# A change to a kernel

A Trainium2 kernel in raw Bass. Each change is traced through the code before it is run; then its result is given, and at the end why.

## The inputs

From the reference program:

~~~python
D_MODEL = 4096
BATCH = 1
SEQ = 256
DEPTH = 1
HEAD_DIM = 128
Q_BLOCK = 128
SUPER_LEN = 1024
ROPE_THETA = 10000.0
NORM_EPS = 1e-6
SB_HEADS = 4
DSA_HEADS = 4
DSA_KV_HEADS = 1
DSA_IDX_HEADS = 4
DSA_IDX_DIM = 64
DSA_TOPK = 256
NSA_HEADS = 4
NSA_KV_HEADS = 1
NSA_CMP_LEN = 32
NSA_CMP_STRIDE = 16
NSA_SLC_LEN = 32
NSA_N_SEL = 8
NSA_WINDOW = 512
NSA_FORCED_SCORE = 1e4
DIL_PATTERNS = ((128, 1), (512, 4), (2048, 16))
DIL_GROUPS = len(DIL_PATTERNS)
DIL_HEADS_PER_GROUP = 2
DIL_MAX_WINDOW = max(w for w, _ in DIL_PATTERNS)
N_BRANCHES = 4
GATE_RANK = 256
PEER_HEADS = 8
PEER_N_KEYS = 64
PEER_EXPERTS = PEER_N_KEYS ** 2
PEER_KEY_DIM = 128
PEER_TOPK = 16
SB_W = SB_HEADS * HEAD_DIM
DSA_Q_W = DSA_HEADS * HEAD_DIM
DSA_KV_W = DSA_KV_HEADS * HEAD_DIM
DSA_IQ_W = DSA_IDX_HEADS * DSA_IDX_DIM
NSA_Q_W = NSA_HEADS * HEAD_DIM
NSA_KV_W = NSA_KV_HEADS * HEAD_DIM
DIL_Q_W = DIL_GROUPS * DIL_HEADS_PER_GROUP * HEAD_DIM
DIL_KV_W = DIL_HEADS_PER_GROUP * HEAD_DIM
def setup_inputs(seed: int = 0) -> dict:
    key = jax.random.key(seed)
    ks = jax.random.split(key, 16)
    def nrm(k, shape, scale):
        return jax.random.normal(k, shape, jnp.float32) * scale
    return {
        'x': nrm(ks[0], (BATCH, SEQ, D_MODEL), 1.0),
        'norm_mix': 1.0 + nrm(ks[1], (DEPTH, D_MODEL), 0.02),
        'w_in': nrm(ks[2], (DEPTH, D_MODEL, IN_WIDTH), D_MODEL ** -0.5),
        'qk_gain': 1.0 + nrm(ks[3], (DEPTH, N_QK_GAINS, HEAD_DIM), 0.02),
        'nsa_pe': nrm(ks[4], (DEPTH, 2, NSA_CMP_LEN, HEAD_DIM), 0.1),
        'nsa_w1': nrm(ks[5], (DEPTH, 2, NSA_CMP_LEN, HEAD_DIM, HEAD_DIM), (NSA_CMP_LEN * HEAD_DIM) ** -0.5),
        'nsa_w2': nrm(ks[6], (DEPTH, 2, HEAD_DIM, HEAD_DIM), HEAD_DIM ** -0.5),
        'gate_down': nrm(ks[7], (DEPTH, D_MODEL, GATE_RANK), D_MODEL ** -0.5),
        'gate_up': nrm(ks[8], (DEPTH, N_BRANCHES, GATE_RANK, D_MODEL), GATE_RANK ** -0.5),
        'w_branch': nrm(ks[9], (DEPTH, BRANCH_WIDTH, D_MODEL), SB_W ** -0.5),
        'w_out': nrm(ks[10], (DEPTH, D_MODEL, D_MODEL), D_MODEL ** -0.5),
        'norm_ffn': 1.0 + nrm(ks[11], (DEPTH, D_MODEL), 0.02),
        'peer_wq': nrm(ks[12], (DEPTH, D_MODEL, PEER_HEADS * PEER_KEY_DIM), D_MODEL ** -0.5),
        'peer_subkeys': nrm(ks[13], (DEPTH, PEER_HEADS, 2, PEER_N_KEYS, PEER_KEY_DIM // 2), (PEER_KEY_DIM // 2) ** -0.5),
        'peer_u': nrm(ks[14], (DEPTH, PEER_EXPERTS, D_MODEL), D_MODEL ** -0.5),
        'peer_v': nrm(ks[15], (DEPTH, PEER_EXPERTS, D_MODEL), (PEER_HEADS * PEER_TOPK) ** -0.5),
    }
def setup_inputs(seed=0):
    import zlib
    import numpy as np
    out = dict(_drawn_inputs(seed))
    spreads = {}
    factors = {'norm_mix': 3.2, 'qk_gain': 8.0, 'nsa_pe': 3.708, 'norm_ffn': 23.199}
    for name, (base, spread) in spreads.items():
        noise = np.random.default_rng([zlib.crc32(name.encode()), seed]).standard_normal(out[name].shape)
        drawn = base * np.exp(spread * noise) if base else spread * noise
        out[name] = __import__('jax').numpy.asarray(drawn.astype(out[name].dtype))
    for name, factor in factors.items():
        out[name] = (out[name] * factor).astype(out[name].dtype)
    return out
~~~

## The kernel

This version passes the check below. Parts that the changes do not touch are left out, as marked.

~~~python
import numpy as np
import concourse.bass as bass
from concourse import mybir
F32 = mybir.dt.float32
F32R = mybir.dt.float32r
BF16 = mybir.dt.bfloat16
U32 = mybir.dt.uint32
ALU = mybir.AluOpType
ACT = mybir.ActivationFunctionType
AX = mybir.AxisListType.X
P = 128
S = 256
NT = S // P
D = 4096
KT = D // P
HD = 128
EPS = 1e-6
SCALE = HD ** -0.5
NEG = -1e38
TAKEN = -3e38
TINY = float(np.finfo(np.float32).tiny)
B_Q, B_K, B_KC, B_IQ, B_IK, B_IW, B_CG, B_VC, B_V = 0, 512, 640, 768, 1024, 1088, 1092, 1104, 1232
C_Q, C_VS, C_VW = 1360, 2128, 2256
D_Q, D_V = 2384, 3408
Z_COL = 3664
A_Q, A_V = 3920, 4944
NCOL = 5456
NG1 = 11
W1C = NCOL // NG1
assert NG1 * W1C == NCOL and W1C <= 512
SKEW = 512 - W1C
FIRST = NCOL - (NG1 - 1) * 512
def in_cols(g):
    return slice(max(FIRST + 512 * (g - 1), 0), FIRST + 512 * g)
def in_width(g):
    return 512 if g else FIRST
HEADS = {
    "b": (B_Q, 6, 5, ((0, 4, 0), (4, 5, 1))),
    "c": (C_Q, 6, 6, ((0, 4, 2), (4, 5, 4), (5, 6, 5))),
    "d": (D_Q, 8, 8, ((0, 6, 6), (6, 8, 7))),
}
OUT_COL = {"b": B_Q, "c": C_Q, "d": D_Q, "a": A_Q}
RING = 4
LEAD = RING - 1
CPG = KT // 2
GRP = D // 512
MERGE = ("b", "c", "d", "a")
MIX_K = {"b": 4, "c": 4, "d": 2, "a": 4}
CH_MIX = NG1 * CPG
MIX_CH, _c = {}, CH_MIX
for _b in MERGE:
    MIX_CH[_b] = _c
    _c += GRP * (1 + MIX_K[_b] // 2)
CH_OUT = _c
CH_WQ = CH_OUT + GRP * CPG
CH_U = CH_WQ + 2 * CPG
CH_V = CH_U + GRP * CPG
CH_END = CH_V + GRP * CPG
GN_MIX = NG1
GN_OUT = GN_MIX + 2 * 4 * GRP
GN_WQ = GN_OUT + GRP
GN_U = GN_WQ + 2
GN_V = GN_U + GRP
CH_F = CH_V + 2 * CPG
PAIRS = GRP // 2
FAST = (0, 2, 4, 6, 8, 10)
NF = len(FAST)
NCMP = (S - 32) // 16 + 1
PH, PK = 8, 16
KB = 1024
NX2 = 24
HOT = 8
ROUNDS = S // HOT
B_READY, C_READY, D_READY, A_READY = 51, 83, 131, 179
NORM_AT = {"b": 52, "c": 91, "d": 132}
NORM_STEP = {"b": 1, "c": 2, "d": 2}
TURNS = [(52, 0, "i", (0,)), (53, 1, "i", (1,)), (54, 2, "i", (2,)),
         (61, 2, "b", (5, 6)), (62, 3, "b", (0, 1)), (64, 2, "b", (2, 3)), (65, 3, "b", (4,)),
         (104, 3, "c", (0, 1)), (106, 2, "c", (2, 3)), (107, 3, "c", (4, 5)),
         (144, 2, "d", (0, 1)), (146, 2, "d", (2, 3)), (148, 2, "d", (4, 5)), (150, 2, "d", (6, 7)),
         (182, 0, "a", (0, 1)), (183, 1, "a", (2, 3)), (184, 2, "a", (4, 5)), (185, 3, "a", (6, 7))]
Z_TURN = 152
INDEX_AT = (57, 64)
INDEX_READ = (61, 70)
CMP_PART = (0, 1, 2, 3, 4, 5, 6, 7, 14, 15, 12, 13, 8, 9, 10, 11)
CMP_LOAD = {30: "a", 32: "b", 34: "c", 46: "d"}
CMP_SPLIT = [33 + 2 * k if k < 8 else 72 + 2 * (k - 8) for k in range(16)]
CMP_B = 66
CMP_HID = (69, 70, 83, 91)
CMP_OUT = 95
PASSES = [("b", 0, 0), ("b", 1, 0),
          ("c", 0, 1), ("c", 0, 2), ("c", 0, 0), ("c", 1, 1), ("c", 1, 2), ("c", 1, 0),
          ("d", 0, 0), ("d", 1, 0)]
PASS_AT = (75, 82, 110, 117, 124, 131, 138, 145, 157, 165)
STICK_Z, STICK_SUM, STICK_V = (189, 205), (201, 218), (213, 225)
STICK_ABS, STICK_EXP, STICK_LN, STICK_EXPS, STICK_HI = (192, 208), (195, 210), (198, 213), (210, 222), (216, 228)
STICK_MASK, STICK_ARG, STICK_W_AT, STICK_LO = (200, 215), (204, 221), (212, 224), (218, 229)
CONST_AT = 22
WARM = 13
ROWS_AT, SQUARES_X, FIRST_OUT = (18, 20, 23, 25), (22, 24, 27, 29), 31
SQUARES_H = (CH_WQ + 5, CH_WQ + 8, CH_WQ + 10, CH_WQ + 13)
ROW_WIDTHS = ((0, 1, 16), (1, 2, 8), (3, 4, 4), (7, 8, 2), (15, 1, 1))
NPAIR = sum(n * w for _, n, w in ROW_WIDTHS)
UNITS = 4
STEPS = 5 * UNITS + 1
TURN_Q, COPY_Q, SCORE_K, COPY_K = 2, 6, 6, 10
RANK_AT = CH_WQ + CPG + COPY_K + 1
SOFTMAX_AT = RANK_AT + (NT * PH // UNITS) * STEPS
PICKS_TURN = SOFTMAX_AT + 1
SCATTER_AT = PICKS_TURN + LEAD + 2
ROUND_AT = {SCATTER_AT + n + n // 11: n for n in range(ROUNDS)}
PUT_END = max(ROUND_AT) + LEAD + 1
WEIGH_AT = {max(PUT_END + 2 + q, CH_V + CPG // 2 + 3 + q - 14 if q >= 14 else 0): q for q in range(CPG)}
WMAT_LO_AT = {max(PUT_END + 4 + q, CH_V + q - 1) if q >= 4 else PUT_END + 4 + q: q for q in range(CPG)}
assert len(WEIGH_AT) == len(WMAT_LO_AT) == CPG and PUT_END + 4 < CH_V
def key_count(br, h, part):
    return NCMP if (br, part) == ("c", 0) else (h + 1) * P
STICK_W = S + S - P
def raw_parts(m4):
    one, two = CPG // RING, CH_MIX // RING
    return m4 + 1 + (min(max(m4 + 1 - one, 0), two - one) if isinstance(m4, int) else two - one)
def chunk_width(s):
    return in_width(s // CPG) if s < CH_MIX else 512
def fast_count(m, kp):
    return (m - 1) * NF + FAST.index(kp)
def first_part(br, part):
    return br != "c" or part == 1
def last_part(br, part):
    return br != "c" or part == 0
def build(nc, io):
    base = (nc.sbuf_base + 31) // 32 * 32
    XT0 = base
    RG0 = XT0 + 64 * KB
    MG0 = RG0 + 12 * RING * KB
    CN0 = MG0 + 32 * KB
    def at(name, shape, dt, off):
        return nc.alloc_sbuf_tensor_at(name, shape, dt, offset=off)
    cursor = [CN0]
    def const(name, shape, dt=F32):
        t = at(name, shape, dt, cursor[0])
        cursor[0] += (int(np.prod(shape[1:])) * 4 + 31) // 32 * 32
        assert cursor[0] <= nc.sbuf_usable_end, name
        return t
    xt_hi = at("xt_hi", [P, KT, S], F32R, XT0)
    xt_lo = at("xt_lo", [P, KT, S], F32R, XT0 + 32 * KB)
    w_raw = at("w_raw", [P, RING, 1024], F32, RG0)
    w_hi = at("w_hi", [P, RING, 1024], F32R, RG0 + 4 * RING * KB)
    w_lo = at("w_lo", [P, RING, 1024], F32R, RG0 + 8 * RING * KB)
    xt_raw = at("xt_raw", [P, KT, S], F32, MG0)
    rows = at("rows", [P, NT, D], F32, MG0)
    feat = {"c": at("feat_c", [P, 6, S], F32, MG0), "b": at("feat_b", [P, 7, S], F32, MG0 + 8 * KB),
            "d": at("feat_d", [P, 8, S], F32, MG0 + 8 * KB), "a": at("feat_a", [P, 8, S], F32, XT0),
            "i": at("idx_t", [P, 3, S], F32, MG0 + 16 * KB)}
    probs_of = [at(f"probs{h}", [P, 6, (h + 1) * P], F32, MG0 + 16 * KB) for h in range(NT)]
    probs_t = at("probs_t", [P, 2, 4, P], F32, MG0 + 22 * KB)
    sel_mask = at("sel_mask", [P, NT, S], F32, MG0 + 26 * KB)
    idx_tmp = at("idx_tmp", [P, S], F32, MG0 + 28 * KB)
    idx_sum = at("idx_sum", [P, S], F32, MG0 + 29 * KB)
    rope_tmp = at("rope_tmp", [P, 8 * HD], F32, MG0 + 28 * KB)
    ident = const("ident", [P, P])
    g_mix = const("g_mix", [P, KT])
    g_ffn = const("g_ffn", [P, KT])
    small = const("small", [P, 320])
    PJ0 = cursor[0]
    proj = const("proj", [P, NT, NCOL])
    row = NCOL * 4
    def over(name, shape, col):
        first = PJ0 + col * 4 // 512 * 512
        second = PJ0 + (row + col * 4 + (0 if col else 511)) // 512 * 512
        return at(name + "_hi", shape, F32R, first), at(name + "_lo", shape, F32R, second)
    warm = at("warm", [P, 5 * P], BF16, PJ0)
    ot = {b: over("ot_" + b, [P, NT, MIX_K[b], P], OUT_COL[b]) for b in MERGE}
    zt = over("zt", [P, NT, 2, P], D_Q + 512)
    tail0 = cursor[0]
    mix_rows = at("mix_rows", [P, 4, 4, NT, 32], F32, PJ0 + row)
    mix_blk = [at(f"mix_blk{i}", [P, 4, 256], F32, PJ0 + 4 * i * KB) for i in range(2)]
    mix_t = [at(f"mix_t{i}", [P, 4, 2, 2, NT, 32], F32, (PJ0 + row + 4 * KB, tail0 + 8 * KB)[i]) for i in range(2)]
    mix_d = [nc.dram_tensor(f"mix_blocks{i}", (4, 32, 4, 256), F32, kind="Internal").ap() for i in range(2)]
    causal = const("causal", [P, NT, S])
    cmp_bp = at("cmp_bp", [P, 2, 32, 3, NCMP], BF16, cursor[0])
    cmp_zero = at("cmp_zero", [P, P], BF16, cursor[0] + 2 * 32 * 3 * NCMP * 2)
    dil = const("dil", [P, NT, 3, S])
    gate = at("gate", [P, 2, NT, 512], F32, tail0)
    rope = const("rope", [P, 3, NT, 64])
    gains = const("gains", [P, 8, HD])
    cmp_mask = const("cmp_mask", [P, NT, NCMP])
    pe_t = const("pe_t", [P, 2, 32])
    cmp_w2 = const("cmp_w2", [P, 2, P])
    cmp_b = const("cmp_b", [P, 2, 32, NCMP])
    cmp_h = const("cmp_h", [P, 2, NCMP])
    def cmp_at(i):
        if i >= 14:
            return PJ0 + (i - 14) * row + in_cols(4).start * 4
        return MG0 + 2 * KB * (i - (8 if 8 <= i < 12 else 1 if i >= 12 else 0))
    cmp_in = {i: at(f"cmp_in{i}", [P, 4 * n, P], F32, cmp_at(i))
              for i, n in ((0, 4), (4, 4), (12, 2), (14, 1), (15, 1), (8, 4))}
    cmp_raw = [cmp_in[f][:, 4 * (i - f):4 * (i - f) + 4, :] for i in range(16)
               for f in (max(f for f in cmp_in if f <= i),)]
    cmp_pc = [at(f"cmp_pc{i}", [P, 3, 4, P], BF16, PJ0 + i // 4 * row + in_cols(5).start * 4 + i % 4 * 3 * KB)
              for i in range(8)]
    k_cmp = at("k_cmp", [NCMP, HD], F32, MG0 + 6 * KB)
    v_cmp = at("v_cmp", [NCMP, HD], F32, MG0 + 6 * KB + 512)
    k_sq = at("k_sq", [NCMP, HD], F32, MG0 + 7 * KB)
    kt_cmp = at("kt_cmp", [P, NCMP], F32, MG0 + 7 * KB + 512)
    stick_z = [at(f"stick_z{u}", [P, 2, STICK_W], F32, XT0 + (8 + 12 * u) * KB) for u in range(2)]
    stick_e = [at(f"stick_e{u}", [P, 2, STICK_W], F32, XT0 + (12 + 12 * u) * KB) for u in range(2)]
    stick_l = [at(f"stick_l{u}", [P, 2, STICK_W], F32, XT0 + (16 + 12 * u) * KB) for u in range(2)]
    strict = at("strict", [P, STICK_W], F32, XT0 + 32 * KB)
    tri = at("tri", [P, 2, P], F32, XT0 + 34 * KB)
    x2_hi = at("x2_hi", [P, NX2, S], F32R, PJ0)
    x2_lo = at("x2_lo", [P, NX2, S], F32R, PJ0 + NX2 * KB)
    x3_hi = at("x3_hi", [P, KT - NX2, S], F32R, XT0 + 40 * KB)
    x3_lo = at("x3_lo", [P, KT - NX2, S], F32R, XT0 + 48 * KB)
    cursor[0] = PJ0 + 2 * NX2 * KB
    key_v = const("key_v", [P, NT, PH, 2, PK])
    key_i = const("key_i", [P, NT, PH, 2, PK], U32)
    pair_v = const("pair_v", [P, NT, PH, PK])
    pair_i = const("pair_i", [P, NT, PH, PK], U32)
    picks = const("picks", [P, NT, 3, PH, PK])
    cand = const("cand", [P, UNITS, NPAIR])
    key_w = const("key_w", [P, 2, NPAIR])
    key_f = const("key_f", [P, UNITS, 2, PK])
    key_d = const("key_d", [P, UNITS, PK])
    pair_n = const("pair_n", [P, UNITS, PK], U32)
    pair_m = const("pair_m", [P, UNITS, PK], U32)
    pair_f = const("pair_f", [P, 2, UNITS, PK])
    row_at = const("row_at", [P, PK])
    fifteen = const("fifteen", [P, UNITS, PK], U32)
    iotas = const("iotas", [P, P])
    iota_h = const("iota_h", [P, P], BF16)
    square = at("square", [P, D], F32, XT0)
    peer_q = at("peer_q", [P, NT, PH * HD], F32, XT0)
    peer_qt = at("peer_qt", [P, PH, S], F32, XT0 + 8 * KB)
    subkeys = at("subkeys", [P, PH, P], F32, XT0 + 16 * KB)
    act_t = at("act_t", [P, KT // 2, 4, 2, NT, 32], F32, XT0)
    key_s = at("key_s", [P, NT, PH, 2, 64], F32, XT0 + 32 * KB)
    act_rows = at("act_rows", [P, 4, 4, NT, 32], F32, XT0 + 56 * KB)
    act_blk = at("act_blk", [P, 4, 256], F32, XT0 + 60 * KB)
    act_d = nc.dram_tensor("act_blocks", (4, 32, 4, 256), F32, kind="Internal").ap()
    T0 = PJ0 + 2 * NX2 * KB
    row_blk = at("row_blk", [P, 4, 256], F32, T0)
    row_t = at("row_t", [P, 4, 2, 2, NT, 32], F32, T0 + 4 * KB)
    row_rows = at("row_rows", [P, 4, 4, NT, 32], F32, T0 + 8 * KB)
    row_d = nc.dram_tensor("row_blocks", (4, 32, 4, 256), F32, kind="Internal").ap()
    kmaj = at("kmaj", [P, 2, S, 2], BF16, T0)
    gate_p = at("gate_p", [P, S, 3, 2], BF16, T0 + 2 * KB)
    hot_q = at("hot_q", [P, 3, HOT, 3, 32], BF16, T0 + 5 * KB)
    hot_1 = at("hot_1", [P, HOT, 32], BF16, T0 + 10 * KB)
    hot_c = [at(f"hot_c{i}", [P, HOT, P], BF16, XT0 + (32 + 2 * i) * KB) for i in range(3)]
    gate_r = at("gate_r", [P, 2, S], F32, XT0 + 38 * KB)
    look = at("look", [P, UNITS, PK, PK], F32, XT0 + 28 * KB)
    wmat = at("wmat", [P, KT, S], F32, MG0)
    h_rows = at("h_rows", [P, NT, D], F32, PJ0)
    s_raw = at("s_raw", [P, 4, NF, P], F32, PJ0 + 32 * KB)
    s_hi = at("s_hi", [P, 4, NF, P], F32R, MG0)
    s_lo = at("s_lo", [P, 4, NF, P], F32R, MG0 + 2 * NF * KB)
    t_raw = at("t_raw", [P, 2, 2, 512], F32, PJ0 + 32 * KB)
    t_hi = at("t_hi", [P, 2, 2, 512], F32R, PJ0 + 40 * KB)
    t_lo = at("t_lo", [P, 2, 2, 512], F32R, PJ0 + 48 * KB)
    sums = [at(f"sums{i}", [P, 512], F32, MG0 + (28 + 2 * i) * KB) for i in range(2)]
    assert 4 * NF <= 28 and PJ0 + 56 * KB <= nc.sbuf_usable_end
    used = [0]
    def piece(n, parts=P):
        used[0] += n
        return small[0:parts, used[0] - n:used[0]]
    rstd_x, ms_x, ms_h, rstd_h = piece(2), piece(4), piece(4), piece(2)
# ... lines 267 to 272 left out
    acc = nc.alloc_psum_tensor("acc", [P, 2, NT, 512], F32)
    side = nc.alloc_psum_tensor("side", [P, 4, 512], F32)
    def sems(*names):
        return [nc.alloc_semaphore(n) for n in names]
    raw_loaded = sems(*(f"raw_loaded{i}" for i in range(RING)))
    hi_ready, lo_ready, chunk_used = sems("hi_ready", "lo_ready", "chunk_used")
# ... lines 279 to 285 left out
    cmp_loaded = {n: nc.alloc_semaphore("cmp_loaded_" + n) for n in "abcd"}
# ... lines 287 to 314 left out
    t_made, t_hi_done, t_lo_done, t_used = sems("t_made", "t_hi_done", "t_lo_done", "t_used")
    half_done, pure_free, block_free, last_stored = sems("half_done", "pure_free", "block_free", "last_stored")
    gates_hi = nc.alloc_semaphore("gates_hi")
    h_stored, h_loaded, gates_put = sems("h_stored", "h_loaded", "gates_put")
    hot_c_ready, hot_q_ready, scattered = sems("hot_c_ready", "hot_q_ready", "scattered")
    wmat_ready, wmat_hi, wmat_lo = sems("wmat_ready", "wmat_hi", "wmat_lo")
    dve_chain, act_chain, pool_chain = sems("dve_chain", "act_chain", "pool_chain")
    def chain(eng, own):
        count = [0]
        def then(instruction):
            count[0] += 1
            instruction.then_inc(own, 1)
            eng.wait_ge(own, count[0])
        return then
    def put_part(n, g):
        return side[:, n % 2, :].rearrange("p (t g q) -> p g q t", g=2, q=32)[:, g]
    def pair_bank(i):
        return (GN_V + i) % 2
    def tile_rows(h):
        return slice(h * P, (h + 1) * P)
    def flat(ap):
        return ap.rearrange("p a b -> p (a b)")
    def by_block(tile):
        return tile.rearrange("p (h a j) -> p h a j", h=NT, a=4)
    def h_tile(k):
        if k < NX2:
            return x2_hi[:, k, :], x2_lo[:, k, :]
        return x3_hi[:, k - NX2, :], x3_lo[:, k - NX2, :]
    def row_part(q, j):
        return row_t[:, :, q % 2, j].rearrange("p a h j -> p h a j")
    def cmp_sums(w):
        return side[:, 2, 384 * w:384 * w + 5 * NCMP]
    def evacuated(eng, group):
        eng.wait_ge(bank_free[group % 2], group // 2 + 1)
        if group:
            eng.wait_ge(bank_free[(group - 1) % 2], (group - 1) // 2 + 1)
    def mix_place(slot):
        for b in MERGE:
            per = 1 + MIX_K[b] // 2
            if MIX_CH[b] <= slot < MIX_CH[b] + GRP * per:
                return b, (slot - MIX_CH[b]) // per, (slot - MIX_CH[b]) % per
    def mix_end(b, n):
        return MIX_CH[b] + (n + 1) * (1 + MIX_K[b] // 2) - 1
    MIX_OUT = {mix_end(b, n) + LEAD: (b, n) for b in MERGE for n in range(GRP)}
    GATE_OUT = {MIX_CH[b] + n * (1 + MIX_K[b] // 2) + LEAD: (b, n) for b in MERGE for n in range(GRP)}
    OUT_OUT = {CH_OUT + (n + 1) * CPG + LEAD: n for n in range(GRP)}
    MIX_BLOCK = {mix_end("a", n) + LEAD + 1: n for n in range(GRP)}
    MIX_STORE = {mix_end("a", n) + LEAD + 5 + i: (n, (2 * i, 2 * i + 1)) for n in range(GRP) for i in range(2)}
    MIX_LOAD = {mix_end("a", n) + LEAD + 8: n for n in range(GRP)}
    MIX_HI = {mix_end("a", n) + LEAD + 8: n for n in range(GRP)}
    ROW_HI = {}
# ... lines 366 to 369 left out
    BLOCK = LEAD + 1
    MOVE_OUT = (BLOCK + 2, BLOCK + 3)
    MOVE_IN = BLOCK + 5
    with nc.Block() as block:
        @block.sync
        def _(sp):
            def load(src, slot, width, used_by=None):
                if used_by is not None:
                    sp.wait_ge(lo_ready, used_by)
                sp.dma_start(w_raw[:, slot, 0:width], src).then_inc(raw_loaded[slot], 16)
            def load_xt(c):
                sp.dma_start(xt_raw[:, 2 * c:2 * c + 2, :], io["xt"][:, 2 * c:2 * c + 2, :]).then_inc(xt_loaded[c], 16)
# ... lines 382 to 385 left out
            def in_tile(chunk, cols):
                return io["w_in"][bass.ds(chunk, 1)].rearrange("a p (j n) -> (a p) j n", j=2)[:, :, cols]
# ... lines 388 to 414 left out
            def stream(first, last):
                with sp.Fori((first - CH_MIX) // RING, (last - CH_MIX) // RING) as g:
                    for c in range(RING):
                        load(io["stream"][bass.ds(g * RING + c, 1)].rearrange("a p n -> (a p) n"), c, 1024,
                             g * RING + (CH_MIX + c - RING + 1))
# ... lines 420 to 454 left out
        def _(pe):
# ... lines 456 to 489 left out
            def warm_up():
                pe.wait_ge(warm_ready, 1)
                for _ in range(WARM):
                    pe.matmul(side[:, 0, :], warm[:, 0:P], warm[:, P:5 * P], start=True, stop=True)
# ... lines 494 to 514 left out
            def xt(k, h):
                return xt_hi[:, k, tile_rows(h)], xt_lo[:, k, tile_rows(h)]
            def x2(k, h):
                if k < NX2:
                    return x2_hi[:, k, tile_rows(h)], x2_lo[:, k, tile_rows(h)]
                return x3_hi[:, k - NX2, tile_rows(h)], x3_lo[:, k - NX2, tile_rows(h)]
            def by_tile(pair):
                return lambda k, h: (pair[0][:, h, k, :], pair[1][:, h, k, :])
            def bank(parity, uses):
                if not (isinstance(uses, int) and uses == 0):
                    pe.wait_ge(bank_free[parity], uses)
# ... lines 526 to 590 left out
            def cmp_second():
                pe.wait_ge(cmp_act, 1)
                for w in range(2):
                    mm = pe.matmul(side[0:NCMP, 2, 128 * (w + 1):128 * (w + 2)], cmp_h[:, w, :], cmp_w2[:, w, :],
                                   start=True, stop=True)
                mm.then_inc(cmp_out, 1)
            def cmp_turn():
                pe.wait_ge(cmp_normed, 1)
                pe.transpose(side[:, 2, 64:64 + NCMP], k_cmp[:], ident[0:NCMP, 0:NCMP]).then_inc(cmp_turned, 1)
# ... lines 600 to 801 left out
            def group_one():
                bank((GN_V + 1) % 2, (GN_V + 1) // 2)
                for s in range(CH_V + CPG, CH_F):
                    c = s - CH_V - CPG
                    products((GN_V + 1) % 2, s, s % RING, xt, 2 * c, 512, c == 0, c == CPG - 1)
            def thrice(o, pair, moving, j, start, stop):
                pe.matmul(o, pair[0], moving[0][j], start=start, stop=False)
                pe.matmul(o, pair[1], moving[0][j], start=False, stop=False)
                return pe.matmul(o, pair[0], moving[1][j], start=False, stop=stop)
            def ring(slot):
                return [[w[:, slot, j * 512:(j + 1) * 512] for j in range(2)] for w in (w_hi, w_lo)]
            def wait_block(m, i, h):
                if m > 1:
                    pe.wait_ge(block_free, 4 * (m - 2) + 2 * i + h + 1)
                elif h == 0:
                    bank(pair_bank(i), (GN_V + 2 + i) // 2)
            def fast_products(m, kp):
                n, a = fast_count(m, kp), CH_F + (m - 1) * 2 * CPG + 2 * kp
                first, last = kp == FAST[0], kp == FAST[-1]
                wa, wb = ring(a % RING), ring((a + 1) % RING)
                q = FAST.index(kp)
                s_tile = [(s_hi[:, i, q, :], s_lo[:, i, q, :]) for i in range(4)]
                t = [[w[:, i // 2, i % 2, :] for i in range(4)] for w in (t_hi, t_lo)]
# ... lines 825 to 850 left out
                if first and m > 1:
                    pe.wait_ge(pure_free, m - 1)
                if first and m == 1:
                    pe.wait_ge(gates_put, ROUNDS)
# ... lines 855 to 892 left out
            for m in range(1, PAIRS):
                for kp in range(CPG):
                    if kp in FAST:
                        fast_products(m, kp)
                    else:
                        plain_products(m, kp)
        @block.scalar
        def _(act):
# ... lines 901 to 903 left out
            def hi(chunk, slot, width, m4):
                act.wait_ge(raw_loaded[slot], raw_parts(m4) * 16)
                if not (isinstance(chunk, int) and chunk < RING):
                    act.wait_ge(chunk_used, chunk - (RING - 1))
                nc.scalar.activation(w_hi[:, slot, 0:width], w_raw[:, slot, 0:width], ACT.Copy).then_inc(hi_ready, 1)
# ... lines 909 to 938 left out
            def z_hi():
                act.wait_ge(z_turned, 1)
                nc.scalar.activation(zt[0][:].rearrange("p a b c -> p (a b c)"), side[:, 2, :], ACT.Copy)\
                    .then_inc(z_hi_done, 1)
            def nsa_gates():
                evacuated(act, 2)
                act.wait_ge(attn_loaded, 96)
                nc.scalar.activation(nsa_gate.rearrange("p (a b) -> p a b", b=12), proj[:, :, B_CG:B_CG + 12],
                                     ACT.Sigmoid).then_inc(nsa_gate_ready, 1)
# ... lines 948 to 962 left out
            def cmp_next(k):
                act.wait_ge(cmp_r1, k + 1)
                nc.scalar.activation(flat(cmp_pc[k % 8][:, 1]), flat(cmp_raw[CMP_PART[k]]), ACT.Copy)\
                    .then_inc(cmp_p2, 1)
            def cmp_gelu():
                act.wait_ge(cmp_summed, 1)
                nc.scalar.activation(cmp_h[:], cmp_h[:], ACT.Gelu_apprx_tanh).then_inc(cmp_act, 1)
# ... lines 970 to 993 left out
            def out_hi(i):
                br, h, part = PASSES[i]
                act.wait_ge(pv_done, i + 1)
                nc.scalar.activation(flat(ot[br][0][:, h]), side[:, 3, 0:MIX_K[br] * P], ACT.Copy)\
                    .then_inc(out_hi_done, 1)
            def stick_flat(t):
                return flat(t[:])
            def stick_scale(u):
                act.wait_ge(stick_scores, u + 1)
                then(nc.scalar.activation(stick_z[u][:], side[:, 2 * u:2 * u + 2, 0:STICK_W], ACT.Copy, scale=SCALE))
                then(nc.scalar.activation(stick_flat(stick_l[u]), stick_flat(stick_z[u]), ACT.Abs))
            def stick_soft_exp(u):
                z = stick_flat(stick_l[u])
                then(nc.scalar.activation(z, z, ACT.Exp, scale=-1.0))
            def stick_soft_ln(u):
                z = stick_flat(stick_l[u])
                nc.scalar.activation(z, z, ACT.Ln, bias=1.0).then_inc(stick_soft, 1)
            def stick_exps(u):
                act.wait_ge(stick_arg, u + 1)
                nc.scalar.activation(stick_flat(stick_e[u]), stick_flat(stick_e[u]), ACT.Exp).then_inc(stick_exp, 1)
            def stick_out_hi(u):
                act.wait_ge(stick_out, u + 1)
                nc.scalar.activation(ot["a"][0][:, :, 2 * u:2 * u + 2, :],
                                     side[:, 2 * u, :].rearrange("p (r h t) -> p h r t", r=2, h=NT), ACT.Copy)\
                    .then_inc(stick_hi, 1)
# ... lines 1019 to 1085 left out
            def copy_queries(n):
                act.wait_ge(pq_turned, n + 1)
                nc.scalar.activation(flat(peer_qt[:, 2 * n:2 * n + 2, :]), side[:, n, :], ACT.Copy)\
                    .then_inc(pq_copied, 1)
# ... lines 1090 to 1095 left out
            def picks_exps():
                act.wait_ge(picks_shifted, 1)
                p = pair_v[:].rearrange("p a b c -> p (a b c)")
                nc.scalar.activation(p, p, ACT.Exp).then_inc(picks_exp, 1)
# ... lines 1100 to 1114 left out
            def wmat_hi_part(q):
                act.wait_ge(wmat_ready, q + 1)
                nc.scalar.activation(flat(xt_hi[:, 2 * q:2 * q + 2, :]), flat(wmat[:, 2 * q:2 * q + 2, :]), ACT.Copy)\
                    .then_inc(wmat_hi, 1)
# ... lines 1119 to 1211 left out
            def hi_half(chunk, slot):
                act.wait_ge(raw_loaded[slot], raw_parts(chunk // RING) * 16)
                act.wait_ge(chunk_used, chunk - (RING - 1))
                nc.scalar.activation(w_hi[:, slot, 512:1024], w_raw[:, slot, 512:1024], ACT.Copy).then_inc(hi_ready, 1)
# ... lines 1216 to 1223 left out
            for m in range(1, PAIRS):
                for kp in range(CPG):
                    s = CH_F + (m - 1) * 2 * CPG + 2 * kp
                    hi(s, s % RING, 1024, s // RING)
                    if kp in FAST:
                        hi_half(s + 1, (s + 1) % RING)
                        t_hi_part(m, kp)
# ... lines 1231 to 1233 left out
        def _(dve):
            then = chain(dve, dve_chain)
            def lo(chunk, slot, width):
                dve.wait_ge(hi_ready, chunk + 1)
                nc.vector.tensor_tensor(w_lo[:, slot, 0:width], w_raw[:, slot, 0:width],
                                        w_hi[:, slot, 0:width].bitcast(F32), ALU.subtract).then_inc(lo_ready, 1)
            def los(base_chunk, c0, c1, width=1024):
                for c in range(c0, c1):
                    lo(base_chunk + c, c % RING, width)
# ... lines 1243 to 1317 left out
            def cmp_rest(k):
                dve.wait_ge(cmp_p1, k + 1)
                raw = flat(cmp_raw[CMP_PART[k]])
                nc.vector.tensor_tensor(raw, raw, flat(cmp_pc[k % 8][:, 0]), ALU.subtract).then_inc(cmp_r1, 1)
            def cmp_last(k):
                dve.wait_ge(cmp_p2, k + 1)
                nc.vector.tensor_tensor(flat(cmp_pc[k % 8][:, 2]), flat(cmp_raw[CMP_PART[k]]),
                                        flat(cmp_pc[k % 8][:, 1]), ALU.subtract).then_inc(cmp_split, 1)
# ... lines 1326 to 1331 left out
            def cmp_squares():
                dve.wait_ge(cmp_out, 1)
                then(nc.vector.tensor_copy(k_cmp[:], side[0:NCMP, 2, 128:256]))
                then(nc.vector.tensor_tensor(k_sq[:], k_cmp[:], k_cmp[:], ALU.mult))
                nc.vector.tensor_reduce(k_ms, k_sq[:], AX, ALU.add).then_inc(cmp_square, 1)
            def cmp_norm():
                dve.wait_ge(cmp_rstd, 1)
                nc.vector.scalar_tensor_tensor(out=k_cmp[:], in0=k_cmp[:], scalar=k_rstd, in1=gains[0:NCMP, 3, :],
                                               op0=ALU.mult, op1=ALU.mult).then_inc(cmp_normed, 1)
            def cmp_copy():
                dve.wait_ge(cmp_turned, 1)
                nc.vector.tensor_copy(v_cmp[:], side[0:NCMP, 2, 256:384])
                nc.vector.tensor_copy(kt_cmp[:], side[:, 2, 64:64 + NCMP]).then_inc(cmp_ready, 1)
# ... lines 1345 to 1402 left out
            def z_lo():
                dve.wait_ge(z_hi_done, 1)
                nc.vector.tensor_tensor(zt[1][:].rearrange("p a b c -> p (a b c)"), side[:, 2, :],
                                        zt[0][:].rearrange("p a b c -> p (a b c)").bitcast(F32), ALU.subtract)\
                    .then_inc(z_lo_done, 1)
            def heads2(t):
                return t[:]
# ... lines 1410 to 1423 left out
            def stick_weigh(u):
                dve.wait_ge(stick_exp, u + 1)
                e2 = heads2(stick_e[u])
                nc.vector.tensor_tensor(e2, e2, strict2, ALU.mult).then_inc(stick_weights, 1)
# ... lines 1428 to 1496 left out
            def add_rows(g, ch0, parity, rows=rows):
                dve.wait_ge(chunk_used, g * CPG + (ch0 + CPG))
                for h in range(NT):
                    dst = rows[:, h, bass.ds(g * 512, 512)]
                    e = nc.vector.tensor_tensor(dst, acc[:, parity, h, :], dst, ALU.add)
                e.then_inc(bank_free[parity], 1)
# ... lines 1503 to 1597 left out
            def shift_picks():
                then(nc.vector.tensor_copy(soft_inv, pv[:, :, 0]))
                nc.vector.tensor_tensor(pv, pv, soft_inv.unsqueeze(2).broadcast_to([P, NT * PH, PK]), ALU.subtract)\
                    .then_inc(picks_shifted, 1)
# ... lines 1602 to 1631 left out
                if n:
                    dve.wait_ge(hot_q_ready, n)
                then(nc.vector.tensor_tensor(
                    hot_1[:].rearrange("p t (q d) -> p t q d", d=2),
                    kmaj[:, 1, t].unsqueeze(2).broadcast_to([P, HOT, 16, 2]),
                    iota_h[:, 0:32].rearrange("p (q d) -> p q d", d=2).unsqueeze(1).broadcast_to([P, HOT, 16, 2]),
                    ALU.is_equal))
                nc.vector.tensor_tensor(
                    hot_q[:, n % 3].rearrange("p t g (q d) -> p t g q d", d=2),
                    hot_1[:].rearrange("p t (q d) -> p t q d", d=2).unsqueeze(2).broadcast_to([P, HOT, 3, 16, 2]),
                    gate_p[:, t].unsqueeze(3).broadcast_to([P, HOT, 3, 16, 2]), ALU.mult).then_inc(hot_q_ready, 1)
                nc.vector.tensor_tensor(
                    hot_c[n % 3][:].rearrange("p t (c d) -> p t c d", d=2),
                    kmaj[:, 0, t].unsqueeze(2).broadcast_to([P, HOT, 64, 2]),
                    iota_h[:].rearrange("p (c d) -> p c d", d=2).unsqueeze(1).broadcast_to([P, HOT, 64, 2]),
                    ALU.is_equal).then_inc(hot_c_ready, 1)
            def add_gates(n):
                dve.wait_ge(gates_hi, n + 1)
                w = wmat[:, :, n * HOT:(n + 1) * HOT]
                nc.vector.tensor_tensor(w, put_part(n, 1), w, ALU.add).then_inc(gates_put, 1)
            def weigh_act(q):
                if q == 0:
                    dve.wait_ge(gates_put, ROUNDS)
                dve.wait_ge(act_moved, 32 * (q // 2 + 1))
                w = wmat[:, 2 * q:2 * q + 2, :].rearrange("p k (h a j) -> p k h a j", h=NT, a=4)
                nc.vector.tensor_tensor(w, w, act_t[:, q].rearrange("p a k h j -> p k h a j"), ALU.mult)\
                    .then_inc(wmat_ready, 1)
            def wmat_lo_part(q):
                dve.wait_ge(wmat_hi, q + 1)
                if q == 4:
                    dve.wait_ge(chunk_used, CH_V)
                if q == 12:
                    dve.wait_ge(act_stored, 64 * GRP)
                nc.vector.tensor_tensor(flat(xt_lo[:, 2 * q:2 * q + 2, :]), flat(wmat[:, 2 * q:2 * q + 2, :]),
                                        flat(xt_hi[:, 2 * q:2 * q + 2, :]).bitcast(F32), ALU.subtract)\
                    .then_inc(wmat_lo, 1)
            def between(s):
                for br, at_slot in NORM_AT.items():
                    i = s - at_slot
                    if 0 <= i < 8 * NORM_STEP[br] and i % NORM_STEP[br] == 0:
                        norm_piece(br, i // NORM_STEP[br])
                for h, at_slot in enumerate(INDEX_READ):
                    if s == at_slot:
                        read_index(h)
                    if at_slot < s <= at_slot + 4:
                        select(h, s == at_slot + 4)
                if s == CMP_B:
                    compressed_blocks()
                if CMP_B < s <= CMP_B + 2:
                    split_blocks(s - CMP_B - 1)
                if s - 1 in CMP_SPLIT:
                    cmp_rest(CMP_SPLIT.index(s - 1))
                if s - 4 in CMP_SPLIT:
                    cmp_last(CMP_SPLIT.index(s - 4))
                if s == CMP_HID[-1] + LEAD:
                    cmp_sum()
                if s == CMP_OUT + LEAD:
                    cmp_squares()
                if s == CMP_OUT + LEAD + 2:
                    cmp_norm()
                if s == CMP_OUT + LEAD + 6:
                    cmp_copy()
                if s == Z_TURN + LEAD + 1:
                    z_lo()
                for i, at_slot in enumerate(PASS_AT):
                    if s == at_slot + 3:
                        mask_scores(i)
                    if s == at_slot + 6:
                        normalise(i)
                    if s == at_slot + 11 and last_part(PASSES[i][0], PASSES[i][2]):
                        out_lo(i)
                if s in STICK_MASK:
                    stick_mask(STICK_MASK.index(s))
                if s in STICK_ARG:
                    stick_args(STICK_ARG.index(s))
                if s in STICK_W_AT:
                    stick_weigh(STICK_W_AT.index(s))
                if s in STICK_LO:
                    stick_out_lo(STICK_LO.index(s))
                if s in MIX_OUT:
                    merge(s, *MIX_OUT[s])
                if s in MIX_BLOCK:
                    block_mix(MIX_BLOCK[s])
                if s - 1 in MIX_HI:
                    mix_lo(MIX_HI[s - 1])
                if s - 1 in ROW_HI:
                    h_lo(ROW_HI[s - 1])
                if s - 2 in OUT_OUT:
                    block_rows(OUT_OUT[s - 2])
                n, at_slot = divmod(s - CH_U - CPG, CPG)
                if 0 <= n < GRP and at_slot == BLOCK:
                    block_act(n)
                if s in OUT_OUT:
                    dve.wait_ge(x_loaded[OUT_OUT[s]], 16)
                    add_rows(OUT_OUT[s], CH_OUT, (GN_OUT + OUT_OUT[s]) % 2)
                if RANK_AT <= s < SOFTMAX_AT:
                    rank((s - RANK_AT) // STEPS, (s - RANK_AT) % STEPS)
                if s == SOFTMAX_AT:
                    shift_picks()
                if s == SOFTMAX_AT + 2:
                    weigh_picks()
                if s == PICKS_TURN + LEAD + 1:
                    copy_picks()
                if s - 1 in ROUND_AT:
                    one_hots(ROUND_AT[s - 1])
                if s - LEAD - 1 in ROUND_AT:
                    add_gates(ROUND_AT[s - LEAD - 1])
                if s in WEIGH_AT:
                    weigh_act(WEIGH_AT[s])
                if s in WMAT_LO_AT:
                    wmat_lo_part(WMAT_LO_AT[s])
                if s == CH_V + CPG + LEAD:
                    dve.wait_ge(h_loaded, 64)
                    add_rows(0, CH_V, GN_V % 2, h_rows)
                if CH_F - 12 <= s < CH_F - 8:
                    s_sum(s - (CH_F - 12))
                if CH_F - 5 <= s < CH_F - 3:
                    s_lo_part(s - (CH_F - 5))
                if s == CH_F - 1:
                    t_sums(1, 0)
            def s_sum(i):
                x = wmat[:, 0:4 * NF].rearrange("p (q e j) (h t) -> p q e j h t", e=2, j=2, h=NT)[:, :, 0]
                a11, a21, a12, a22 = (x[:, :, j, h] for j in range(2) for h in range(NT))
                in0, in1, op = ((a21, a22, ALU.add), (s_raw[:, 0], a11, ALU.subtract),
                                (a11, a21, ALU.subtract), (a12, s_raw[:, 1], ALU.subtract))[i]
                if i == 0:
                    dve.wait_ge(wmat_lo, CPG)
                    dve.wait_ge(wmat_hi, CPG)
                e = nc.vector.tensor_tensor(s_raw[:, i], in0, in1, op)
                if i == 3:
                    e.then_inc(s_made, 1)
                else:
                    then(e)
            def s_lo_part(i):
                dve.wait_ge(s_hi_done, i + 1)
                out, raw, hi = (x[:, 2 * i:2 * i + 2].rearrange("p i q t -> p (i q t)") for x in (s_lo, s_raw, s_hi))
                nc.vector.tensor_tensor(out, raw, hi.bitcast(F32), ALU.subtract).then_inc(s_lo_done, 2)
            def t_sums(m, kp):
                n, s = fast_count(m, kp), CH_F + (m - 1) * 2 * CPG + 2 * kp
                a = s % RING
                if n == 0:
                    dve.wait_ge(s_lo_done, 4)
                else:
                    dve.wait_ge(t_lo_done, 2 * n)
                for i in range(2):
                    dve.wait_ge(raw_loaded[a + i], raw_parts(s // RING) * 16)
                nc.vector.tensor_tensor(
                    t_raw[:, 0], w_raw[:, a + 1, :].rearrange("p (j n) -> p j n", j=2), w_raw[:, a:a + 2, 0:512],
                    ALU.subtract).then_inc(t_made, 1)
                dve.wait_ge(t_made, 2 * n + 1)
                then(nc.vector.tensor_tensor(t_raw[:, 1, 0], w_raw[:, a + 1, 512:1024], t_raw[:, 0, 0], ALU.subtract))
                nc.vector.tensor_tensor(t_raw[:, 1, 1], w_raw[:, a, 512:1024], t_raw[:, 1, 0], ALU.subtract)\
                    .then_inc(t_made, 1)
            def t_lo_part(m, kp):
                n = fast_count(m, kp)
                for d in range(2):
                    dve.wait_ge(t_hi_done, 2 * n + d + 1)
                    nc.vector.tensor_tensor(flat(t_lo[:, d]), flat(t_raw[:, d]), flat(t_hi[:, d]).bitcast(F32),
                                            ALU.subtract).then_inc(t_lo_done, 1)
            def lo_half(chunk, slot):
                dve.wait_ge(hi_ready, chunk + 1)
                nc.vector.tensor_tensor(w_lo[:, slot, 512:1024], w_raw[:, slot, 512:1024],
                                        w_hi[:, slot, 512:1024].bitcast(F32), ALU.subtract).then_inc(lo_ready, 1)
            def block_rows_of(m, i, h):
                n = 2 * m + i
                return h_rows[:, h, n * 512:(n + 1) * 512]
            def add_pure(m, step):
                u, v = sums[0][:], sums[1][:]
                p1, p5, p6, p7 = (side[:, i, :] for i in range(4))
                if step == 0:
                    dve.wait_ge(t_used, m * NF)
                    c = block_rows_of(m, 0, 0)
                    nc.vector.tensor_tensor(c, p1, c, ALU.add)
                    then(nc.vector.tensor_copy(u, p1))
                elif step == 1:
                    then(nc.vector.tensor_tensor(u, p6, u, ALU.add))
                    then(nc.vector.tensor_tensor(v, p5, u, ALU.add))
                elif step == 2:
                    c = block_rows_of(m, 1, 0)
                    nc.vector.tensor_tensor(c, c, v, ALU.add)
                    then(nc.vector.tensor_tensor(u, p7, u, ALU.add))
                else:
                    c = block_rows_of(m, 0, 1)
                    nc.vector.tensor_tensor(c, c, u, ALU.add)
                    then(nc.vector.tensor_tensor(v, p5, u, ALU.add))
                    c = block_rows_of(m, 1, 1)
                    nc.vector.tensor_tensor(c, c, v, ALU.add).then_inc(pure_free, 1)
            def add_block(m, i, h):
                s = CH_F + m * 2 * CPG - 2 + i
                if h == 0:
                    dve.wait_ge(half_done, 2 * (m - 1) + i + 1)
                else:
                    dve.wait_ge(chunk_used, s + 1)
                c = block_rows_of(m, i, h)
                nc.vector.tensor_tensor(c, acc[:, pair_bank(i), h, :], c, ALU.add).then_inc(block_free, 1)
            def end_of_pair(m, i):
                if m == 0:
                    if i == 1:
                        add_rows(1, CH_V, pair_bank(1), h_rows)
                else:
                    for h in range(NT):
                        add_block(m, i, h)
            nc.vector.memset(warm[:], 0.0).then_inc(warm_ready, 1)
            nc.vector.memset(cmp_zero[:], 0.0).then_inc(zero_ready, 1)
            nc.vector.memset(half_exp, -0.5).then_inc(half_ready, 1)
            dve.wait_ge(g_mix_loaded, 16)
            for s in range(CH_V + 2 * CPG):
                if s < CPG:
                    for k in (2 * s, 2 * s + 1):
                        dve.wait_ge(xt_hi_done, k + 1)
                        nc.vector.scalar_tensor_tensor(
                            out=xt_lo[:, k, :], in0=xt_raw[:, k, :], scalar=g_mix[:, k:k + 1],
                            in1=xt_hi[:, k, :].bitcast(F32), op0=ALU.mult, op1=ALU.subtract).then_inc(xt_lo_done, 1)
                lo(s, s % RING, 2 * chunk_width(s))
                between(s)
            for m in range(1, PAIRS):
                for kp in range(CPG):
                    s = CH_F + (m - 1) * 2 * CPG + 2 * kp
                    if kp == 1:
                        end_of_pair(m - 1, 0)
                    lo(s, s % RING, 1024)
                    if kp in FAST:
                        lo_half(s + 1, (s + 1) % RING)
                        t_lo_part(m, kp)
                        continue
                    if kp == 1:
                        end_of_pair(m - 1, 1)
                    if kp in (13, 14):
                        add_pure(m, 2 * (kp - 13))
                    lo(s + 1, (s + 1) % RING, 1024)
                    if kp + 1 in FAST:
                        t_sums(m, kp + 1)
                    elif kp == CPG - 1 and m + 1 < PAIRS:
                        t_sums(m + 1, 0)
                    if kp in (13, 14):
                        add_pure(m, 2 * (kp - 13) + 1)
            for i in range(2):
                end_of_pair(PAIRS - 1, i)
        @block.gpsimd
        def _(pool):
            then = chain(pool, pool_chain)
            def rsqrt_mean(out, total, n, parts=P):
                w = out.shape[1]
                then(nc.gpsimd.tensor_scalar(out, total, 1.0 / n, EPS, ALU.mult, ALU.add))
                return nc.gpsimd.tensor_tensor(out, out, half_exp[0:parts, 0:w], ALU.pow)
            def row_rstd(rstd, ms, squares):
                pool.wait_ge(squares_done, squares)
                halves = ms.rearrange("p (h a) -> p h a", a=2)
                then(nc.gpsimd.tensor_tensor(rstd, halves[:, :, 0], halves[:, :, 1], ALU.add))
                rsqrt_mean(rstd, rstd, D).then_inc(rstd_ready, 1)
            def branch_rstd(br):
                for h in range(NT):
                    pool.wait_ge(head_ms_done, "bcd".index(br) * NT + h + 1)
                    n = HEADS[br][2]
                    rsqrt_mean(head_rstd[br, h][:, 0:n], head_ms[br, h][:, 0:n], HD).then_inc(head_rstd_done, 1)
            pool.wait_ge(half_ready, 1)
            row_rstd(rstd_x, ms_x, 4)
            branch_rstd("b")
            branch_rstd("c")
            pool.wait_ge(cmp_square, 1)
            rsqrt_mean(k_rstd, k_ms, HD, NCMP).then_inc(cmp_rstd, 1)
            branch_rstd("d")
            pool.wait_ge(chunk_used, CH_MIX)
            for s in range(NT):
                pool.dma_start(strict[:, s * S:S + s * P], io["strict"][:, s, s * P:S]).then_inc(stick_loaded, 16)
            pool.dma_start(tri[:], io["tri"]).then_inc(stick_loaded, 16)
            pool.wait_ge(gate_used, len(MERGE) * GRP)
            pool.dma_start(iotas[:], io["iotas"]).then_inc(iotas_loaded, 16)
            for i in range(2):
                pool.wait_ge(mix_moved[i], 16 * (GRP // 2))
            for n in range(GRP):
                pool.wait_ge(chunk_used, CH_OUT + 2 + 12 * n)
                pool.dma_start(rows[:, :, n * 512:(n + 1) * 512], io["x"][:, :, n * 512:(n + 1) * 512])\
                    .then_inc(x_loaded[n], 16)
            pool.wait_ge(chunk_used, CH_WQ)
            pool.dma_start(subkeys[:], io["subkeys"]).then_inc(subkeys_loaded, 16)
            row_rstd(rstd_h, ms_h, 8)
            evacuated(pool, GN_WQ - 1)
            for h in range(NT):
                pool.wait_ge(chunk_used, CH_WQ + CPG * (h + 1))
                pool.dma_start(io["h"][:, h, :], rows[:, h, :]).then_inc(h_stored, 16)
            pool.wait_ge(chunk_used, CH_V)
            pool.wait_ge(h_stored, 32)
            for q in range(4):
                pool.wait_ge(chunk_used, CH_V + 3 * q)
                pool.dma_start(h_rows[:, :, q * 1024:(q + 1) * 1024], io["h"][:, :, q * 1024:(q + 1) * 1024])\
                    .then_inc(h_loaded, 16)
            pool.wait_ge(h_loaded, 64)
            for n in range(GRP - 2):
                if n < 2:
                    pool.wait_ge(bank_free[(GN_V + n) % 2], (GN_V + n) // 2 + 1)
                else:
                    pool.wait_ge(block_free, 2 * (n - 1))
                pool.dma_start(io["out"][:, :, n * 512:(n + 1) * 512],
                               h_rows[:, :, n * 512:(n + 1) * 512]).then_inc(stored, 16)
            pool.wait_ge(stored, 16 * (GRP - 2))
def tiles(w, width):
    k, n = w.shape
    return (w.reshape(k // 256, 2, P, n // width, width).transpose(3, 0, 2, 1, 4)
            .reshape(n // width, k // 256, P, 2 * width))
def kernel(x, norm_mix, w_in, qk_gain, nsa_pe, nsa_w1, nsa_w2, gate_down, gate_up, w_branch, w_out,
           norm_ffn, peer_wq, peer_subkeys, peer_u, peer_v):
    import concourse.bacc as bacc
    from concourse.bass_utils import run_bass_kernel_spmd
    arr = {k: np.asarray(v) for k, v in dict(
        x=x, norm_mix=norm_mix, w_in=w_in, qk_gain=qk_gain, nsa_pe=nsa_pe, nsa_w1=nsa_w1, nsa_w2=nsa_w2,
        gate_down=gate_down, gate_up=gate_up, w_branch=w_branch, w_out=w_out, norm_ffn=norm_ffn,
        peer_wq=peer_wq, peer_subkeys=peer_subkeys, peer_u=peer_u, peer_v=peer_v).items()}
    f = np.float32
    widths = (512, 512, 512, 512, 128, 128, 256, 64, 4, 512, 128, 128, 128, 128, 128, 128, 12, 768, 256, 256)
    names = ("aq", "ak", "av", "bq", "bk", "bv", "biq", "bik", "biw", "cq", "ckc", "cvc", "cks", "cvs", "ckw", "cvw",
             "cg", "dq", "dk", "dv")
    col = dict(zip(names, np.split(arr["w_in"][0], np.cumsum(widths)[:-1], axis=1)))
    w1 = np.concatenate([col[n] for n in ("bq", "bk", "ckc", "biq", "bik", "biw", "cg", "cvc", "bv",
                                          "cq", "cks", "ckw", "cvs", "cvw", "dq", "dk", "dv")]
                        + [arr["gate_down"][0]] + [col[n] for n in ("aq", "ak", "av")], axis=1)
    wb = np.split(arr["w_branch"][0], (512, 1024, 1536), axis=0)
    parts = []
    for b in (1, 2, 3, 0):
        gu, w = tiles(arr["gate_up"][0, b], 512), tiles(wb[b], 512)
        parts.append(np.concatenate([gu, w], axis=1).reshape(-1, P, 1024))
    parts.append(tiles(arr["w_out"][0], 512).reshape(-1, P, 1024))
    parts.append(tiles(arr["peer_wq"][0], 512).reshape(-1, P, 1024))
    order = lambda w: w.reshape(64, 32, 2, D).transpose(1, 2, 0, 3).reshape(D, D)
    parts.append(tiles(order(arr["peer_u"][0]).T, 512).reshape(-1, P, 1024))
    parts.append(tiles(order(arr["peer_v"][0]), 512).reshape(-1, P, 1024))
    stream = np.concatenate(parts, axis=0)
    sk = np.zeros((P, PH, P), f)
    for b in range(2):
        sk[64 * b:64 * b + 64, :, 64 * b:64 * b + 64] = arr["peer_subkeys"][0, :, b].transpose(2, 0, 1)
    t = np.arange(S)
    d = t[:, None] - t[None, :]
    by_tile = lambda m: np.ascontiguousarray(m.reshape((NT, P) + m.shape[1:]).swapaxes(0, 1), dtype=f)
    keep = lambda m: np.where(m, 0.0, NEG).astype(f)
    dil = np.stack([keep((d >= 0) & (d <= w) & (d % r == 0)) for w, r in ((128, 1), (512, 4), (2048, 16))], axis=1)
    inv = f(10000.0) ** (-np.arange(0, HD, 2, dtype=f) / f(HD))
    ang = (t.astype(f)[:, None] * inv[None, :]).astype(f)
    rope = np.stack([by_tile(np.cos(ang)), by_tile(np.sin(ang)), by_tile(-np.sin(ang))], axis=1)
    k = np.arange(P)
    host = {
        "w_in": tiles(w1, W1C).reshape(-1, P, 2 * W1C),
        "stream": stream,
        "xt": arr["x"][0].T.reshape(KT, P, S).transpose(1, 0, 2),
        "x": arr["x"][0].reshape(NT, P, D).transpose(1, 0, 2),
        "g_mix": arr["norm_mix"][0].reshape(KT, P).T,
        "g_ffn": arr["norm_ffn"][0].reshape(KT, P).T,
        "gains": arr["qk_gain"][0].reshape(1, 8, HD),
        "cmp_w1": arr["nsa_w1"][0].transpose(0, 2, 1, 3),
        "cmp_w2": arr["nsa_w2"][0].transpose(1, 0, 2),
        "pe_t": arr["nsa_pe"][0].transpose(2, 0, 1),
        "subkeys": sk,
        "ident": np.eye(P, dtype=f),
        "iotas": np.broadcast_to(np.arange(P, dtype=f), (P, P)),
        "causal": by_tile(keep(d >= 0)),
        "dil": by_tile(dil),
        "strict": by_tile((d > 0).T.astype(f)),
        "rope": rope,
        "tri": np.stack([-(k[:, None] >= k[None, :]).astype(f), -np.ones((P, P), f)], axis=1),
        "cmp_mask": by_tile(keep(t[:, None] >= 16 * np.arange(NCMP)[None, :] + 31)),
    }
    host = {n: np.ascontiguousarray(a) for n, a in host.items()}
    nc = bacc.Bacc("TRN2", target_bir_lowering=False, num_devices=1)
    io, maps = {}, {}
    for n, a in host.items():
        io[n] = nc.dram_tensor("in_" + n, a.shape, F32, kind="ExternalInput").ap()
        maps["in_" + n] = a
    out = nc.dram_tensor("out_h", (1, S, D), F32, kind="ExternalOutput").ap()
    io["h"] = nc.dram_tensor("h_rows_d", (P, NT, D), F32, kind="Internal").ap()
    io["out"] = out.rearrange("a (h p) d -> p (a h) d", p=P)
    io["gains"] = io["gains"].rearrange("a g d -> a (g d)").broadcast_to([P, 8 * HD]).rearrange("p (g d) -> p g d", d=HD)
    build(nc, io)
    r = run_bass_kernel_spmd(nc, [maps], core_ids=[0])
    return r.results[0]["out_h"]
~~~

## The check

Each version is built for the chip and then run in the instruction-level simulator with its race detector on. The run must end, and the outputs must be finite and agree with the reference within bounds. A version can fail by a data race, a semaphore race, a deadlock, NaN or inf, wrong values, a read of memory that it has not written, or a refusal by the build. The simulator fills memory that was never written with NaN and refuses most reads of bytes that still belong to an earlier tile.

## Change 1, to the kernel above

~~~diff
--- before.py
+++ after.py
@@ -63,7 +63,7 @@
 GN_V = GN_U + GRP
 CH_F = CH_V + 2 * CPG
 PAIRS = GRP // 2
-FAST = (0, 2, 4, 6, 8, 10)
+FAST = (0, 2, 4, 6, 8, 10, 12)
 NF = len(FAST)
 NCMP = (S - 32) // 16 + 1
 PH, PK = 8, 16
@@ -1829,6 +1829,7 @@
                     if i == 1:
                         add_rows(1, CH_V, pair_bank(1), h_rows)
                 else:
+                    dve.wait_ge(pure_free, m)
                     for h in range(NT):
                         add_block(m, i, h)
             nc.vector.memset(warm[:], 0.0).then_inc(warm_ready, 1)
@@ -1856,15 +1857,17 @@
                         continue
                     if kp == 1:
                         end_of_pair(m - 1, 1)
-                    if kp in (13, 14):
-                        add_pure(m, 2 * (kp - 13))
+                    if kp == CPG - 1:
+                        add_pure(m, 0)
+                        add_pure(m, 1)
                     lo(s + 1, (s + 1) % RING, 1024)
+                    if kp == CPG - 1:
+                        add_pure(m, 2)
+                        add_pure(m, 3)
                     if kp + 1 in FAST:
                         t_sums(m, kp + 1)
                     elif kp == CPG - 1 and m + 1 < PAIRS:
                         t_sums(m + 1, 0)
-                    if kp in (13, 14):
-                        add_pure(m, 2 * (kp - 13) + 1)
             for i in range(2):
                 end_of_pair(PAIRS - 1, i)
         @block.gpsimd
~~~

### Trace

1. The diff, hunk by hunk.
- `FAST = (0, 2, 4, 6, 8, 10, 12)`: NF goes from 6 to 7. It touches `s_raw`, `s_hi`, `s_lo`, the wmat slice in `s_sum`, `fast_count`, the t_* counts and the `t_used` targets. In each pair, kp=12 moves from plain to fast on PE, ACT and DVE.
- `end_of_pair`: a DVE `wait_ge(pure_free, m)` before the `add_block` calls for m≥1.
- DVE main loop: the four `add_pure` steps move from kp 13 and 14 to kp 15, two before `lo(s + 1)` and two after. They touch `side` banks 0-3, `sums`, `h_rows`, `pure_free`.

2. Space.
`s_raw` is 4·7·128·4 = 14336 B, at PJ0+32 KiB to 46 KiB. `s_hi` is MG0 to 14 KiB, `s_lo` 14 to 28 KiB, and `sums` start at MG0+28 KiB, so they just touch. The assertion `4 * NF <= 28` reads 28 <= 28 and holds. `h_rows` is 2·4096·4 = 32 KiB and ends at PJ0+32 KiB, below `s_raw`. The key tiles and the one-hot tiles begin at T0 = PJ0+48 KiB, above its end.

3. Does the extra 2 KiB of `s_raw` (44 to 46 KiB) hit live bytes?
- It covers part of `x2_lo` (24 to 48 KiB), last read by PE for the U products. DVE passes `dve.wait_ge(chunk_used, CH_V)` in `wmat_lo_part(4)`, ahead of `s_sum`.
- It also overlaps `t_hi` (40 to 48 KiB). The first `t_hi` needs `t_made`, which follows `dve.wait_ge(s_lo_done, 4)`. The two `s_lo_part` calls add 2 each after reading all of `s_raw`, and each waited for `s_hi_done`.

4. `s_sum` indices.
`wmat[:, 0:4 * NF]` is tiles 0:28 of 32. "(q e j)" with e=0 gives tiles 4q and 4q+1. q=0 gives 0,1; q=3 gives 12,13; q=6 gives 24,25. kp=12 needs tiles 2·12 = 24 and 25, and `FAST.index(12)` is 6, within the q size of 7. All wmat parts exist by then through `wait_ge(wmat_lo, CPG)`.

5. Does `s_hi` or `s_lo` overwrite wmat before it is read?
The sums read up to tile 25, which lies under `s_lo` (14 to 28 KiB). `s_lo_part(0)` is on DVE after `s_hi_done`, later than all four sums. The fourth sum increments `s_made`; the ACT wait on it is in left-out lines. The lo-part readers of wmat are covered by `wmat_lo` at 16 before the first sum. No earlier writer is introduced by the growth in the printed lines.

6. Slots for the new fast step.
CH_MIX = 176, CH_OUT = 264, CH_WQ = 392, CH_U = 424, CH_V = 552, CH_F = 584, which is 0 modulo 4. Even kp uses slots 0,1 and odd kp slots 2,3.
For m=1, DVE kp=11 runs `t_sums(1, 12)`: s = 608, a = 0, n = 6, so it waits `t_lo_done` ≥ 12, the six earlier steps at two each. It also waits for raw slots 0 and 1, whose reload waits on `lo_ready` for chunks 604 and 605 (kp=10). DVE issued those at kp=10, so the wait is served. Kp=14 then reloads slots 0,1 after the `lo` and `lo_half` of kp=12; those come after `t_sums(1, 12)` on the DVE queue, and `lo`/`lo_half` themselves read the raw bytes.

7. Counts over pairs.
`fast_count(1, 12)` = 6, `fast_count(2, 0)` = 7, `fast_count(3, 12)` = 20. `t_made` and `t_hi_done` advance by two per step, so `2 * n + d + 1` follows: 13 and 14 for n=6, 15 and 16 for n=7. `add_pure(m, 0)` waits `t_used` ≥ 7, 14, 21. `last = kp == FAST[-1]` now names kp=12, so the group's end moves with it. The matmuls, the `t_used` increment and the body of `t_hi_part` are left out; the printed heads are parameterised by FAST.

8. Are the `side` sums complete when read at kp=15?
Step 0 waits `t_used` for 7m. In addition `lo(s)` at kp=15 needs `hi_ready`, and ACT's `hi` waited `chunk_used` ≥ chunk−3. With the chunk at pair offset 30, offsets up to 26 are used, which include 24 and 25 of kp=12. The old distance was the same: kp 13 against 10. PE's plain steps at 13 to 15 belong to `acc`; the next writer of `side` is `fast_products(m + 1, 0)` behind `pe.wait_ge(pure_free, m-1)` as evaluated for that pair.

9. Does moving the steps break a read after a write on DVE?
The Trainium skill's VectorE page says a same-engine read after write needs a semaphore.
Step 0: the u copy is inside `then`. Step 1: u and v are each inside `then`. Step 2 reads v and updates u with `then`. Step 3 reads u; the new v is in `then` before the last c. Each c block is distinct: (0,0), (1,0), (0,1), (1,1). The `lo(s + 1)` in between touches only `w_raw`, `w_hi`, `w_lo`. The intermediates are all waited.

10. `add_block` after `add_pure`.
For pair m, `add_block` reads the same `h_rows` blocks. `pure_free` gains one per pair, on the last c: 1, 2, 3 after pairs 1, 2, 3. `end_of_pair(1, ·)` runs in pair 2 at kp=1 and waits for 1; `end_of_pair(3, ·)` runs after the loop and waits for 3. The increment is earlier on the same queue in each case, so the wait cannot block for ever, and it orders the last pair, where no `t_sums` follows. With m=0 the branch is not taken. Only this one place increments `pure_free`, so no other increment can meet the wait.

11. Can the later release form a cycle?
PE's `fast_products(2, 0)` waits `pure_free` ≥ 1. DVE reaches it through `lo` of offset 30, `t_used` ≥ 7, and `lo` of offset 31. ACT's hi of offset 31 needs `chunk_used` through offset 27, i.e. kp=13. PE reaches kp=13 without needing pair 2, because the splits for kp=13 and 14 were issued earlier. After that `t_sums(2, 0)` needs raw slots 0,1, reloaded once kp=14's `lo` is done. Then kp=0 of pair 2 runs on DVE, and kp=1 calls `end_of_pair(1, 0)`, waiting for `half_done` from pair 1, and frees PE's `wait_block`. These edges close no cycle: DVE reaches kp=1 of pair 2 without waiting for PE's kp=0 of that pair.

12. Stores.
Pool sends block n≥2 after `block_free` ≥ 2(n−1): 2 for n=2, from `add_block(1, 0, ·)`. Those additions come after the new wait, so the pure sums for the block are in place. The stores of the last two blocks are in left-out lines on another engine.

13. Operands and numerics.
`s_sum` outputs are [128, 7, 128] fp32 in SBUF with SBUF inputs, and the `s_lo_part` views are 1792 elements; both start at partition 0. The 2x2 identity is applied to the same kind of k-tile pair as the other six, with T from `w_raw` of slots 0 and 1; one further step adds little rounding.

14. Weighing.
No printed line fails. The riskiest new accesses are the `side` reads at kp=15, closed by `dve.wait_ge(t_used, m * NF)`, and the `h_rows` update in the final pair, closed by `dve.wait_ge(pure_free, m)`. The remaining doubt is in the left-out PE and ACT bodies, which could hold a count tied to the old six. The forecast is that the version runs to the end with correct values.

Verdict before the run: it passes the check (chance of passing: 86 in 100).

### Result

The version passed the check. It also gave the right result on a Trainium2 chip.

## Why change 1 passed

A near version failed with a data race:

~~~text
RaceCondition: Single-core race (core 0)
READ(h_rows_168) without proper synchronization with prior op WRITE(h_rows_168) which is DVE instruction #1850, but this READ is only synchronized with DVE instructions through #1849.
Prior Instruction I-19369 : DVE TensorTensor wait:S[dve_chain]>=431 out=[dt.float32@h_rows_168_set+7680:[[8192, 128], [1, 512]]] in=[dt.float32@h_rows_168_set+7680:[[8192, 128], [1, 512]], dt.float32@sums1_176_set:[[512, 128], [1, 512]]] op=AluOpType.add  update:S[pure_free]++1
[cut]
~~~

From that version to this one:

~~~diff
--- before.py
+++ after.py
@@ -1830,4 +1830,5 @@
                         add_rows(1, CH_V, pair_bank(1), h_rows)
                 else:
+                    dve.wait_ge(pure_free, m)
                     for h in range(NT):
                         add_block(m, i, h)
~~~

The change could most easily have broken at the end of the last pair. `add_pure(m, 2)` and `add_pure(m, 3)` now run after `lo(s + 1, ...)` at `kp == CPG - 1`. For m=3 no later DVE split follows, and `end_of_pair(PAIRS - 1, i)` comes at once. `add_block` waits on `half_done` or `chunk_used`, which tell nothing about the last `c` write on DVE's own queue.

The near version lacks only `dve.wait_ge(pure_free, m)`. Its message names a DVE write at h_rows+7680 with `update:S[pure_free]++1`. As elements, 7680 = 4096 + 7·512, which is h=1, n=7: the last write of `add_pure(3, 3)`. The reader is likely `add_block(3, 1, 1)`, synchronised only through #1849, one short of #1850. Here the wait for 3 is met only by that write's increment.

In the kernel before the change, step 3 ran at kp=14. The splits of kp=15 came later on DVE, and the PE products that consume them likely ordered the write before the counts `add_block` waits on. For m=1 and 2, later DVE work likely does the same.

The rule that a same-engine read after write needs a semaphore is from the VectorE page of the Trainium skill; if the reader is that `add_block`, the message shows the checker enforcing it.

The trace in hindsight. One detail of step 2 is false, without effect: not all key and one-hot tiles begin at T0, since `key_s` and the `hot_c` tiles start at XT0+32 KiB, which the larger `s_raw` does not touch either. Step 10 decided the case: it tied `pure_free` to the last `c` and saw that the wait "orders the last pair, where no `t_sums` follows", exactly the pair in the near version's message. Step 9 closed the intermediates, step 11 the possible cycle, and steps 4, 6 and 7 the new indices and counts: tiles 24 and 25, slot 0 at s = 608, n = 6. Steps 7, 8 and 11 rested partly on the left-out PE and ACT bodies, as did the ACT wait on `s_made` in step 5; the last stores in step 12 rested on the left-out sync body. The simulator pass settles these doubts for the checker, including counts tied to six fast steps; the separate chip run gave the right result.

To carry over. When a DVE update is moved behind the last instruction whose consumers indirectly ordered it, check the final trip, where nothing follows, for a wait or an explicit drain that covers that update before the same bytes are read again on DVE.
